# A change to a kernel

A Trainium2 kernel in raw Bass. Each change is traced through the code before it is run; then its result is given, and at the end why.

## The inputs

From the reference program:

~~~python
D_MODEL = 2048
BATCH = 1
SEQ = 256
DEPTH = 2
HEAD_DIM = 128
N_SLOTS = D_MODEL // HEAD_DIM
N_EVEN = (DEPTH + 1) // 2
N_ODD = DEPTH // 2
NSA_HEADS = 8
NSA_GROUPS = 2
NSA_HPG = NSA_HEADS // NSA_GROUPS
CMP_BLOCK = 32
CMP_STRIDE = 16
CMP_HIDDEN = 256
SEL_BLOCK = 64
SEL_TOP_N = 16
WINDOW = 512
MLA_HEADS = 8
MLA_Q_RANK = 512
MLA_KV_RANK = 256
MLA_NOPE = 128
MLA_ROPE = 64
MLA_V = 128
DSA_HEADS = 16
DSA_KV_HEADS = 4
IDX_HEADS = 16
IDX_DIM = 64
IDX_ROPE = 32
DSA_TOPK_MAX = 256
REL_BUCKETS = 32
REL_MAX_DIST = 128
FFN_HIDDEN = 4096
CONV_WIDTH = 3
ROPE_THETA = 10000.0
EPS = 1e-6
Q_BLOCK = 128
NEG = -1e30
FORCE = 1e9
EVEN_COLS = NSA_HEADS * HEAD_DIM + 6 * NSA_GROUPS * HEAD_DIM + 3 * NSA_HEADS + MLA_Q_RANK + MLA_KV_RANK + MLA_ROPE
EVEN_OUT = NSA_HEADS * HEAD_DIM + MLA_HEADS * MLA_V
ODD_COLS = DSA_HEADS * HEAD_DIM + 2 * DSA_KV_HEADS * HEAD_DIM + IDX_HEADS * IDX_DIM + IDX_DIM + IDX_HEADS
ODD_OUT = DSA_HEADS * HEAD_DIM
~~~

The reference program's inputs, by name, type and shape:

~~~text
x: float32 [1, 256, 2048]
c: float32 [1, 2048]
rel_bias: float32 [32, 16]
ada_w: float32 [2, 2, 2048, 6144]
ada_b: float32 [2, 2, 6144]
norm_g: float32 [2, 2, 2048]
ev_w_in: float32 [1, 2048, 3416]
ev_w_out: float32 [1, 2048, 2048]
nsa_qk_g: float32 [1, 2, 128]
cmp_pe: float32 [1, 2, 32, 128]
cmp_w1: float32 [1, 2, 4096, 256]
cmp_b1: float32 [1, 2, 256]
cmp_w2: float32 [1, 2, 256, 128]
cmp_b2: float32 [1, 2, 128]
mla_q_norm_g: float32 [1, 512]
mla_kv_norm_g: float32 [1, 256]
mla_w_uq: float32 [1, 512, 1536]
mla_w_ukv: float32 [1, 256, 2048]
mla_nope_g: float32 [1, 2, 128]
mla_rope_g: float32 [1, 2, 64]
od_w_in: float32 [1, 2048, 4176]
od_w_out: float32 [1, 2048, 2048]
dsa_qk_g: float32 [1, 2, 128]
ffn_w_up: float32 [2, 2048, 8192]
ffn_conv_w: float32 [2, 3, 8192]
ffn_conv_b: float32 [2, 8192]
ffn_w_down: float32 [2, 4096, 2048]
~~~

## The kernel

This version passes the check below. Parts that the changes do not touch are left out, as marked.

~~~python
import math
from contextlib import ExitStack, contextmanager
import numpy as np
import concourse.bass as bass
from concourse import mybir
F32 = mybir.dt.float32
F32R = mybir.dt.float32r
ALU = mybir.AluOpType
ACT = mybir.ActivationFunctionType
AX_X = mybir.AxisListType.X
P = 128
D = 2048
S = 256
ST = S // P
KT = D // P
# ... lines 16 to 22 left out
NCMP = S // CMP_STRIDE - 1
# ... lines 24 to 26 left out
EPS, NEG = 1e-6, -1e30
TAKEN = -3e38
E_Q, E_KV, E_GATE = 0, NSA_H * HD, NSA_H * HD + 6 * NSA_G * HD
E_CQ = E_GATE + 3 * NSA_H
E_CKV, E_KPE = E_CQ + Q_RANK, E_CQ + Q_RANK + KV_RANK
# ... lines 32 to 37 left out
O_COLS = O_IW + IDX_H
NB = 512
UK = 2
RING = 4
UNIT = UK * NB
ROWS = {}
# ... lines 44 to 99 left out
        self.handle, self.n = handle, 0
class Lane:
# ... lines 102 to 107 left out
    def after(self):
        if self.last is not None:
            self.eng.wait_ge(self.last[0].handle, self.last[1])
    @contextmanager
    def loop(self, start, end, per, tail):
        base = {s: s.n for s in per}
        assert base[tail] > 0
        self.after()
        with self.eng.Fori(start, end) as i:
            for s, k in per.items():
                s.n = base[s] + (i - start) * k
            self.last = (tail, tail.n)
            yield i
        for s, k in per.items():
            s.n = base[s] + k * (end - start)
        self.last = (tail, tail.n)
NATIVE = ("cmp", "uq", "ukv")
AHEAD = 3
def weight_plan():
    at, native, plan, skipped = 0, 0, {}, {}
# ... lines 128 to 133 left out
def trunk_program(nc, x, c, rel_bias, ada_w, ada_b, norm_g, ev_w_in, ev_w_out, nsa_qk_g, cmp_pe, cmp_w1, cmp_b1,
# ... lines 135 to 140 left out
    PAIRS_BEFORE = {(0, "in"): 0, (0, "out"): 8, (1, "in"): 16, (1, "out"): 24,
                    (2, "in"): 40, (2, "out"): 48, (3, "in"): 56, (3, "out"): 64}
    ctx = ExitStack()
    with ctx:
        def sb(name, shape, dt=F32):
            return ctx.enter_context(nc.sbuf_tensor(name, shape, dt))
        def sem(name):
            return ctx.enter_context(nc.semaphore(name))
        def sig(name):
            return Signal(sem(name))
        x_sb = sb("x_sb", [P, ST, D])
        with nc.sbuf_tensor("hT", [P, KT, S], F32) as hT:
# ... lines 153 to 155 left out
        acc = sb("acc", [P, 3, D])
        aring = sb("aring", [P, 2, D])
        ring_hi = sb("ring_hi", [P, RING, UNIT], F32R)
        with nc.sbuf_tensor("ring", [P, RING, UNIT], F32) as ring:
            pass
        ring_lo = sb("ring_lo", [P, RING, UNIT], F32R)
        con = sb("con", [P, C_COLS])
        prm = sb("prm", [P, PRM])
# ... lines 164 to 173 stand in the diff
        sm = sb("sm", [P, 3, 2])
        rw = sb("rw", [P, 3, 2])
        cbias = sb("cbias", [P, ST, NCMP, NSA_H])
        gs = sb("gs", [P, 3])
        NORMED = ST * O_COLS
        SPLIT = NORMED + ST * D
        def layout(*tensors):
            with ExitStack() as region:
                return [region.enter_context(nc.sbuf_tensor(*t)) for t in tensors]
        wide, side, kT, kpT, qT, knT, qpT, L, PT = layout(
            ("wide", [P, NORMED], F32),
            ("side", [P, 7168], F32),
            ("kT", [P, 4, S], F32), ("kpT", [ROPE, S], F32), ("qT", [P, 2, S], F32), ("knT", [P, 2, S], F32),
# ... lines 187 to 192 stand in the diff
                                   ("act_hi", [P, FT, S], F32R))
        _, cbuf, sgate, rtmp = layout(("below_cbuf", [P, SPLIT + KT * S], F32),
# ... lines 195 to 204 left out
        xn = side[:, 0:ST * D].rearrange("p (t n) -> p t n", t=ST)
# ... lines 206 to 236 left out
            return 4 * (u // 2) + 3 + u % 2
        params_in = sem("params_in")
# ... lines 239 to 245 stand in the diff
        pe_s, act_s, dve_s, pool_s = sig("pe_s"), sig("act_s"), sig("dve_s"), sig("pool_s")
        ada_used = sig("ada_used")
        acc_clear = sig("acc_clear")
        cols_done = sig("cols_done")
        hi_ok, lo_ok = sig("hi_ok"), sig("lo_ok")
# ... lines 251 to 253 left out
        cs_ok, ones_ok = sig("cs_ok"), sig("ones_ok")
        modc_ok = sig("modc_ok")
        xsq, xsd, xn_ok = sig("xsq"), sig("xsd"), sig("xn_ok")
# ... lines 257 to 260 left out
        res_out = sig("res_out")
        up_conv, up_silu, up_pair = sig("up_conv"), sig("up_silu"), sig("up_pair")
        cw_ok, gconv = sig("cw_ok"), sig("gconv")
# ... lines 264 to 276 left out
        def _(sp):
            def row_load(r, at, src):
                n = src.shape[0]
                sp.dma_start(rows[at:at + n, r, :], src).then_inc(rows_in, 16)
# ... lines 281 to 294 left out
            for dst, src in ((con[:, :], k_con), (hot, k_hot), (negrow, k_neg), (tbl, rel_bias),
# ... lines 296 to 298 left out
                sp.dma_start(dst, src).then_inc(params_in, 16)
            sp.dma_start(x_sb[:, :, :], x.rearrange("o (t p) n -> p (o t) n", p=P)).then_inc(x_in, 16)
            def unit(idx, u, src, dst):
                if not (isinstance(idx, int) and idx < RING):
                    sp.wait_ge(unit_used.handle, idx - (RING - 1))
                sp.dma_start(dst, src).then_inc(landed[u % RING], 16)
            def matrix(first, w, units, c0, n, idx_extra=0):
                for u in range(units):
                    g = first + u
                    src = wsrc(w, u * UK, UK, c0, n).rearrange("(k p) n -> p k n", p=P)
# ... lines 309 to 344 left out
            for b in range(4):
                sp.wait_ge(res_out.handle, 3 * 4 + b + 1)
# ... lines 347 to 396 stand in the diff
        EV_UNITS += [("mla", h) for h in range(MLA_H)]
        OD_UNITS = [("dsa", h) for h in range(DSA_H)]
# ... lines 399 to 418 left out
        EVA, ODA = Att("ev", EV_UNITS), Att("od", OD_UNITS)
        LAG = 2
        S_B, T_B, O_B, Q_B = 0, 2, 4, 6
# ... lines 422 to 430 left out
        def pe_attention(pe, lane, att):
            units, qh = att.units, att.qh
            def queries(n):
# ... lines 434 to 438 left out
                if q >= (1 if kind == "mla" else 2):
                    pe.wait_ge(att.q_ok.handle, q if kind == "mla" else q - 1)
# ... lines 441 to 450 left out
            def logits(n):
                q, b = qh[n], S_B + n % 2
                kind, h = units[n]
                pe.wait_ge(att.q_ok.handle, q + 1)
                if n >= 2:
                    pe.wait_ge(att.l_ok.handle, n - 1)
# ... lines 457 to 474 left out
            def output(n):
                kind, h = units[n]
                b = T_B + n % 2
                pe.wait_ge(att.w_ok.handle, n + 1)
                if n >= 2:
                    pe.wait_ge(att.pt_ok.handle, n - 1)
# ... lines 481 to 489 left out
            def values(n):
# ... lines 491 to 493 left out
                if first and q >= 2:
                    pe.wait_ge(att.o_out.handle, q - 1)
                pe.wait_ge(att.pt_ok.handle, n + 1)
# ... lines 497 to 500 left out
                else:
# ... lines 502 to 505 left out
                    late = ps[:, O_B + q % 2, P:S]
# ... lines 507 to 524 left out
        def _(pe):
            lane = Lane(pe)
            def wait_unit(u, extra=0):
                pe.wait_ge(landed[u % RING], extra * 4 + 16 * (u // RING + 1))
# ... lines 529 to 546 left out
                ins = nc.tensor.matmul(ps[:, b, :], con[:, C_FLIP:C_FLIP + P], wide[:, b * 512:(b + 1) * 512], start=True, stop=True)
            lane.done(ins, flipped)
# ... lines 549 to 563 stand in the diff
                        pe.wait_ge((hT_act if b % 2 == 0 else hT_dve).handle, 8 * n + 2 * ((b - 4) // 2 + 1))
                    for k in range(2):
                        for t in range(ST):
                            ins = nc.tensor.transpose(ps[:, 4 + b % 4, k * S + t * P:k * S + (t + 1) * P],
                                                      xn[:, t, (2 * b + k) * P:(2 * b + k + 1) * P], ident)
                    lane.done(ins, xT)
            h_parts = ((lambda k: hT_hi[:, k, :]), (lambda k: hT_lo[:, k, :]))
            act_parts = ((lambda k: act_hi[:, k, :]), (lambda k: act_lo[:, k, :]))
            def rows_block(name, first, units, n, bank, left, extra=0, pairs_before=None):
                for u in range(units):
# ... lines 574 to 576 left out
                    else:
                        pe.wait_ge(lo_ok.handle, extra + nth(name, first + u))
# ... lines 579 to 594 left out
            def in_proj(name, n, pairs, cols, seen):
# ... lines 596 to 598 left out
                with pe.Fori(1, pairs) as i:
                    for b in range(2):
                        pe.wait_ge(proj_out.handle, i * 2 + (seen + b - 1))
                        rows_block(name, 8 * b, 8, NB, 2 * b, h_parts, i * 16)
                unit_used.n = base + (pairs - 1) * 16
# ... lines 604 to 610 stand in the diff
            def out_side(name, n, units, left):
                rows_block(name, 0, units, NB, 0, left, pairs_before=PAIRS_BEFORE[n, "out"])
                if n % 2 == 1:
                    pe.wait_ge(up_pair.handle, 32 * (n // 2 + 1))
                gate_rows(n)
                rows_block(name, units, units, NB, 2, left)
                for b in range(2):
                    pe.wait_ge(res_out.handle, 4 * n + 1 + b)
                    rows_block(name, units * (2 + b), units, NB, 2 * b, left)
            def up(name, f):
                def one_pass(i):
                    for s in range(2):
                        if f > 0 or not isinstance(i, int):
                            pe.wait_ge(up_pair.handle, i * 8 + (32 * f + 4 * s - 4))
                        for gv in range(2):
                            for u in range(8):
                                at = 16 * s + 8 * gv + u
                                g = PLAN[name] + at
                                pe.wait_ge(lo_ok.handle, i * 32 + nth(name, at))
                                if isinstance(i, int) and at < 8:
                                    pe.wait_ge(h_lo.handle, PAIRS_BEFORE[2 * f + 1, "in"] + u + 1)
                                w_hi, w_lo = (r[:, g % RING, :].rearrange("p (k n) -> p k n", k=UK) for r in (ring_hi, ring_lo))
                                for k in range(UK):
                                    for q in range(4):
                                        o = ps[:, 4 * s + 2 * gv + q // 2, (q % 2) * S:(q % 2 + 1) * S]
                                        hi, lo = (w[:, k, q * P:(q + 1) * P] for w in (w_hi, w_lo))
                                        start, stop = u == 0 and k == 0 and q % 2 == 0, u == 7 and k == UK - 1
                                        kt = u * UK + k
                                        nc.tensor.matmul(o, hi, hT_hi[:, kt, :], start=start, stop=False, skip_group_check=True)
                                        nc.tensor.matmul(o, hi, hT_lo[:, kt, :], start=False, stop=False, skip_group_check=True)
                                        ins = nc.tensor.matmul(o, lo, hT_hi[:, kt, :], start=False, stop=stop,
                                                               skip_group_check=True)
                                lane.done(ins, unit_used)
# ... lines 644 to 646 left out
            def even_mixer():
# ... lines 648 to 659 left out
                for b in range(3):
# ... lines 661 to 664 left out
                    for k in range(2):
                        col = (E_CQ + (2 * b + k) * P) if b < 2 else E_CKV + k * P
# ... lines 667 to 709 left out
                pe.wait_ge(EVA.o_out.handle, NSA_H + MLA_H)
            def odd_mixer():
# ... lines 712 to 742 left out
                pe_attention(pe, lane, ODA)
                pe.wait_ge(ODA.o_out.handle, DSA_H)
# ... lines 745 to 752 stand in the diff
                    out_side("ev_out", n, 8, h_parts)
                elif n == 2:
# ... lines 755 to 757 left out
                else:
                    up(f"up{n // 2}", n // 2)
                    pe.wait_ge(up_pair.handle, 32 * (n // 2) + 28)
                    out_side(f"down{n // 2}", n, 16, act_parts)
        @block.scalar
        def _(act):
            lane = Lane(act)
            def run(sig_, out_, in_, f, chain=False, **kw):
                if chain:
                    lane.after()
# ... lines 768 to 777 stand in the diff
            act.wait_ge(flipped.handle, 1)
            for b in range(8):
                run(bias_ok, bias[:, 2 * b:2 * b + 2, :], ps[:, b, :].rearrange("p (h s) -> p h s", h=2), ACT.Copy)
            def high(name, u, extra=0, w=UNIT):
                g = PLAN[name] + u
                act.wait_ge(landed[g % RING], extra * 4 + 16 * (g // RING + 1))
                run(hi_ok, ring_hi[:, g % RING, 0:w], ring[:, g % RING, 0:w], ACT.Copy)
            def highs(name, u0, u1, extra=0, w=UNIT):
# ... lines 786 to 799 stand in the diff
                        act.wait_ge(xT.handle, 8 * n + b + 1)
                        for k in range(2):
                            kt = 2 * b + k
                            run(hT_act, hT[:, kt, :], ps[:, 4 + b % 4, k * S:(k + 1) * S], ACT.Identity,
                                bias=modc[:, 0, kt:kt + 1], scale=modc[:, 1, kt:kt + 1])
                        act.wait_ge(hT_act.handle, hT_act.n)
                    else:
                        act.wait_ge(hT_dve.handle, 8 * n + b + 1)
                    run(h_hi, hT_hi[:, 2 * b:2 * b + 2, :], hT[:, 2 * b:2 * b + 2, :], ACT.Copy)
# ... lines 809 to 828 left out
            def out_side(name, n, units, next_name):
                for u in range(units):
                    if n % 2 == 1:
                        act.wait_ge(up_pair.handle, 32 * (n // 2) + turns_for(u))
# ... lines 833 to 837 left out
                    else:
                        run(h_hi, hT_hi[:, 2 * u:2 * u + 2, :], hT[:, 2 * u:2 * u + 2, :], ACT.Copy)
                        if u >= AHEAD:
                            high(name, u)
                highs(name, units, units + AHEAD)
# ... lines 843 to 849 stand in the diff
                run(sig_, scr[:, 0:width], src, ACT.Square, chain=True, scale=width ** -0.5, accum_out=st[:, col:col + 1])
            def attention(att):
                units, qh = att.units, att.qh
                def queries(n):
                    if n >= len(units) or n not in att.first_of:
                        return
                    q = qh[n]
                    kind, h = units[n]
                    act.wait_ge(att.q_raw.handle, q + 1)
                    if q >= 2:
                        act.wait_ge(att.s_ok.handle, att.last_of[q - 2] + 1)
                    bank = Q_B if kind == "mla" else Q_B + q % 2
                    if kind == "mla":
                        run(None, qpT[:, q % 2, :], ps[0:ROPE, Q_B + 1, 0:S], ACT.Copy, scale=(HD + ROPE) ** -0.5)
                        run(None, knT[:, q % 2, :], ps[:, Q_B, S:2 * S], ACT.Copy, scale=prm[:, ROWS["nope_g"][0] + 1:ROWS["nope_g"][0] + 2])
                    g = {"dsa": 1, "mla": 2}.get(kind, 0)
                    run(att.q_ok, qT[:, q % 2, :], ps[:, bank, 0:S], ACT.Copy, scale=gs[:, g:g + 1])
                def exps(n):
                    kind, h = units[n]
                    act.wait_ge(att.l_ok.handle, n + 1)
                    for t, off, nk in ((1, 0, S), (0, S, P)):
                        if kind == "cmp":
                            off, nk = t * NCMP, NCMP
                        run(att.p_ok if t == 0 else None, L[:, n % 3, off:off + nk], L[:, n % 3, off:off + nk], ACT.Exp,
                            bias=nmx[:, n % 3, t:t + 1], accum_out=sm[:, n % 3, t:t + 1])
                def probs(n):
                    kind, h = units[n]
                    act.wait_ge(att.t_ok.handle, n + 1)
                    if n >= 2:
                        act.wait_ge(att.o_ok.handle, n - 1)
                    if kind == "cmp":
                        run(att.pt_ok, PT[0:NCMP, n % 2, 0:S], ps[0:NCMP, T_B + n % 2, 0:S], ACT.Copy)
                    else:
                        run(att.pt_ok, PT[:, n % 2, :], ps[:, T_B + n % 2, 0:3 * P], ACT.Copy)
                queries(0)
                for n in range(len(units) + LAG):
                    queries(n + 1)
                    if n < len(units):
                        exps(n)
                    if n >= LAG:
                        probs(n - LAG)
            def even_mixer():
# ... lines 892 to 904 left out
                for b in range(2):
                    run(ek_ok, kT[:, 2 * b:2 * b + 2, :], ps[:, 4 + b, :].rearrange("p (k s) -> p k s", k=2), ACT.Copy,
                        scale=prm[:, ROWS["nsa_g"][0] + 1:ROWS["nsa_g"][0] + 2])
                for b in range(3):
                    act.wait_ge(ek_T.handle, 3 + b)
                    for k in range(2):
                        col = ROWS["qn_g"][0] + 2 * b + k
# ... lines 912 to 914 left out
                for a in range(2):
                    act.wait_ge(unit_used.handle, PLAN["cmp"] + 8 * (a + 1))
                    for hc in range(2):
                        col = ROWS["b1"][0] + 2 * a + hc
                        run(hid_ok, hid[:, a, hc, :], ps[:, 2 * a + hc, 0:NSA_G * NCMP], ACT.Gelu_apprx_tanh, bias=prm[:, col:col + 1])
                act.wait_ge(kc_T.handle, 1)
                for g in range(NSA_G):
                    run(kc_sq, scr[0:NCMP, g * HD:(g + 1) * HD], ps[0:NCMP, 4, g * HD:(g + 1) * HD], ACT.Square, scale=HD ** -0.5,
                        accum_out=st[0:NCMP, 60 + g:61 + g])
# ... lines 924 to 931 left out
                for t in range(ST):
                    for h in range(MLA_H):
                        q0 = h * (HD + ROPE)
                        for j, (src, wd) in enumerate(((qf[:, t, q0:q0 + HD], HD), (qf[:, t, q0 + HD:q0 + HD + ROPE], ROPE),
                                                       (kvf[:, t, h * 2 * HD:h * 2 * HD + HD], HD))):
                            run(mla_sq, msq[:, 0:wd], src, ACT.Square, chain=True, scale=wd ** -0.5,
                                accum_out=st[:, 24 * t + 8 * j + h:24 * t + 8 * j + h + 1])
# ... lines 939 to 944 left out
                act.wait_ge(EVA.o_out.handle, NSA_H + MLA_H)
            def odd_mixer():
# ... lines 947 to 952 left out
                for b in range(2):
                    run(dk_ok, kT[:, 2 * b:2 * b + 2, :], ps[:, 4 + b, :].rearrange("p (k s) -> p k s", k=2), ACT.Copy,
                        scale=prm[:, ROWS["dsa_g"][0] + 1:ROWS["dsa_g"][0] + 2])
# ... lines 956 to 970 left out
                act.wait_ge(ODA.o_out.handle, DSA_H)
            def up_tile(f, before, r, s, extra=0):
                q, b = BANK_TURNS[r], r % 2
                if not (isinstance(extra, int) and f == 0 and before < 2):
                    act.wait_ge(up_pair.handle, extra + (32 * f + before - 1))
# ... lines 976 to 979 left out
                act.wait_ge(gconv.handle, extra + (32 * f + before + 1))
                run(up_silu, sgate[:, b, :], cbuf[:, b, 0, :], ACT.Silu)
            def up(name, f):
                def one_pass(i):
                    for s in range(2):
                        first = isinstance(i, int) and s == 0
                        for u in range(16):
                            if not (first and u < AHEAD):
                                high(name, 16 * s + u, i * 32)
                            if not first and u % 3 == 2 and u < 12:
                                if u == 2:
                                    act.wait_ge(cw_ok.handle, i * 4 + (16 * f + 2 * s))
                                    act.wait_ge(unit_used.handle, i * 32 + (PLAN[name] + 16 * s))
                                up_tile(f, 4 * s - 4 + u // 3, u // 3, 1 - s, i * 8)
# ... lines 994 to 997 left out
                act.wait_ge(cw_ok.handle, 16 * (f + 1))
# ... lines 999 to 1014 left out
        def _(dve):
            lane = Lane(dve)
            v = nc.vector
            def put(ins, sig_=None):
                lane.done(ins, sig_ if sig_ is not None else dve_s)
# ... lines 1020 to 1025 left out
            put(v.tensor_tensor(cbias[:, :, :, :].rearrange("p t j h -> p (t j) h"),
                                ps[:, 3, 0:ST * NCMP * NSA_H].rearrange("p (a h) -> p a h", h=NSA_H),
                                con[:, C_CMASK:C_VALID].unsqueeze(2).broadcast_to([P, ST * NCMP, NSA_H]), ALU.add), cb_ok)
            lane.after()
# ... lines 1030 to 1065 stand in the diff
                put(v.tensor_tensor(ring_lo[:, g, 0:w], ring[:, g, 0:w], ring_hi[:, g, 0:w].bitcast(F32), ALU.subtract), lo_ok)
            def lows(name, u0, u1, extra=0, w=UNIT):
                for u in range(u0, u1):
                    low(name, u, extra, w)
# ... lines 1070 to 1075 left out
            def modulate(n):
                dve.wait_ge(cols_done.handle, n + 1)
# ... lines 1078 to 1081 left out
                before = PAIRS_BEFORE[n, "in"]
                for b in range(1, 8, 2):
                    dve.wait_ge(xT.handle, 8 * n + b + 1)
                    for k in range(2):
                        kt = 2 * b + k
                        put(v.tensor_scalar(hT[:, kt, :], ps[:, 4 + b % 4, k * S:(k + 1) * S], modc[:, 1, kt:kt + 1],
                                            modc[:, 0, kt:kt + 1], ALU.mult, ALU.add), hT_dve)
                    if b > 1:
# ... lines 1090 to 1095 stand in the diff
                dve.wait_ge(unit_used.handle, PLAN[name] + units * (b + 1))
                cols = slice(b * NB, (b + 1) * NB)
# ... lines 1098 to 1103 left out
            def out_side(name, n, units, next_name):
                before = PAIRS_BEFORE[n, "out"]
                for u in range(units):
# ... lines 1107 to 1110 left out
                    if u >= AHEAD:
                        low(name, u)
# ... lines 1113 to 1154 stand in the diff
                put(v.tensor_tensor(a, x1, cos, ALU.mult))
                put(v.tensor_tensor(b, x2, sin, ALU.mult))
                put(v.tensor_tensor(c_, x1, sin, ALU.mult))
                put(v.tensor_tensor(d_, x2, cos, ALU.mult))
                lane.after()
                put(v.tensor_tensor(x1, a, b, ALU.subtract))
# ... lines 1161 to 1167 stand in the diff
                    dve.wait_ge(att.s_ok.handle, n + 1)
                    if n >= 3:
                        dve.wait_ge(att.t_ok.handle, n - 2)
                    lane.after()
                    src = ps[:, S_B + n % 2, :]
# ... lines 1173 to 1187 left out
                def weights(n):
                    kind, h = units[n]
                    dve.wait_ge(att.p_ok.handle, n + 1)
# ... lines 1191 to 1193 left out
                    if kind in ("cmp", "slc", "win"):
                        col = E_GATE + 3 * h + ("cmp", "slc", "win").index(kind)
# ... lines 1196 to 1202 left out
                def output(n):
# ... lines 1204 to 1206 left out
                    dve.wait_ge(att.o_ok.handle, n + 1)
                    put(v.tensor_copy(hT[:, q, :], ps[:, O_B + q % 2, 0:S]), att.o_out)
                for n in range(len(units) + 5):
                    if n < len(units):
                        logits(n)
                    if 0 <= n - 1 < len(units):
# ... lines 1213 to 1218 stand in the diff
                dve.wait_ge(ev_sq.handle, 31)
                put(v.reciprocal(st[:, 0:30], st[:, 0:30]))
# ... lines 1221 to 1237 left out
                for a in range(2):
                    for g in range(NSA_G):
                        for hh in range(2):
                            src = ps[:, 6 + a, g * S + 16 * hh:g * S + 16 * hh + 240].rearrange("p (j l) -> p j l", l=16)
# ... lines 1242 to 1251 left out
                put(v.reciprocal(st[0:NCMP, 60:62], st[0:NCMP, 60:62]))
                lane.after()
# ... lines 1254 to 1261 stand in the diff
                put(v.reciprocal(st[:, 0:48], st[:, 0:48]))
                lane.after()
                for t in range(ST):
# ... lines 1265 to 1275 left out
                    tmp = [L[:, :, :].rearrange("p b s -> p (b s)")[:, j * 256:(j + 1) * 256].rearrange("p (h d) -> p h d", h=MLA_H)
                           for j in range(4)]
# ... lines 1278 to 1284 stand in the diff
                for t in range(ST):
                    iq3 = od[:, t, O_IQ:O_IK].rearrange("p (h d) -> p h d", h=IDX_H)
# ... lines 1287 to 1328 left out
                        put(v.match_replace(work, m8, cur, TAKEN))
                        cur = work
# ... lines 1331 to 1337 stand in the diff
                for gv in range(2):
                    for tap in range(2):
# ... lines 1340 to 1345 left out
                dve.wait_ge(up_silu.handle, extra + (32 * f + before + 1))
                lane.after()
# ... lines 1348 to 1365 stand in the diff
                        put(v.tensor_copy(cw_now[:, s, 0:3, :, :], cw4[:, :, :, four(i, 8, 4 * s)]), cw_ok)
                        put(v.tensor_copy(cw_now[:, s, 3, :, :], cb3[:, :, four(i, 8, 4 * s)]), cw_ok)
                        for u in range(16):
                            if not (first and u < AHEAD):
                                low(name, 16 * s + u, i * 32)
                            if not first and u % 3 == 2 and u < 12:
# ... lines 1372 to 1388 stand in the diff
                    even_mixer()
                    out_side("ev_out", n, 8, "up0")
# ... lines 1391 to 1410 left out
~~~

## The check

Each version is built for the chip and then run in the instruction-level simulator with its race detector on. The run must end, and the outputs must be finite and agree with the reference within bounds. A version can fail by a data race, a semaphore race, a deadlock, NaN or inf, wrong values, a read of memory that it has not written, or a refusal by the build. The simulator fills memory that was never written with NaN and refuses most reads of bytes that still belong to an earlier tile.

## Change 1, to the kernel above

~~~diff
--- before.py
+++ after.py
@@ -164,10 +164,10 @@
         ropeg = sb("ropeg", [P, 2 * ROPE])
         ones = sb("ones", [P, P])
         cs = sb("cs", [P, KT])
-        cs_now = sb("cs_now", [P, 4])
+        cs_now = sb("cs_now", [P, 6])
         cw_now = sb("cw_now", [P, 2, 4, 2, 4])
         modc = sb("modc", [P, 2, KT])
-        xst = sb("xst", [P, 2])
+        xst = sb("xst", [P, 4, ST])
         st = sb("st", [P, 64])
         mx = sb("mx", [P, 3, 2])
         nmx = sb("nmx", [P, 3, 2])
@@ -187,6 +187,7 @@
             ("qpT", [ROPE, 2, S], F32),
             ("L", [P, 3, 3 * P], F32),
             ("PT", [P, 2, 3 * P], F32))
+        _, first_ring = layout(("below_first_ring", [P, NORMED + 7168], F32), ("first_ring", [P, 2, D], F32))
         _, hT_hi = layout(("below_hT_hi", [P, SPLIT], F32), ("hT_hi", [P, KT, S], F32R))
         actF, = layout(("actF", [P, FT * S], F32))
         act_lo, _, act_hi = layout(("act_lo", [P, FT, S], F32R), ("below_act_hi", [P, NORMED - FT * S], F32),
@@ -239,7 +240,7 @@
         x_in = sem("x_in")
         rows_in = sem("rows_in")
         landed = [sem(f"landed{s}") for s in range(RING)]
-        ada_landed = [sem(f"ada_landed{s}") for s in range(2)]
+        ada_landed = [sem(f"ada_landed{s}") for s in range(4)]
         toep_out, toep_in, out_stored = sem("toep_out"), sem("toep_in"), sem("out_stored")
         acc_bias = sem("acc_bias")
         unit_used = sig("unit_used")
@@ -347,50 +348,61 @@
                 sp.dma_start(out.rearrange("o (t p) n -> p (o t) n", p=P)[:, :, b * NB:(b + 1) * NB],
                              x_sb[:, :, b * NB:(b + 1) * NB]).then_inc(out_stored, 16)
             sp.wait_ge(out_stored, 64)
-        GROUPS = [(-1, (0, 1)), (0, (2, 0, 1)), (1, (2, 0, 1)), (2, (2, 0, 1)), (3, (2,))]
-        def sub_of(g, third):
-            return g if third == 2 else g + 1
-        def first_ada(g):
-            return {-1: 0, 0: 32, 1: 80, 2: 128, 3: 176}[g]
+        FIRST_MOD = 2 * KT
+        MOD_PASSES = (3, 4, 4, 4)
+        ONE, TWO = [(0, 1, 0), (1, 1, 0)], [(0, 2, 0), (1, 2, 0), (0, 2, 1), (1, 2, 1)]
+        GATE4 = [(2, 4, k) for k in range(4)]
+        MOD_PASS = (GATE4 + ONE, GATE4 + TWO, GATE4 + ONE, GATE4)
+        MOD_REST = ([(2, k) for k in range(12, KT)] + [(t, k) for k in range(3, KT) for t in (0, 1)],
+                    [(t, k) for k in range(8, KT) for t in (0, 1)],
+                    [(t, k) for k in range(4, KT) for t in (0, 1)], [])
+        GATE_UNITS = (3 * 6 + 4, 4 * 8, 4 * 6, KT)
+        def first_mod(n):
+            return FIRST_MOD + 3 * KT * n
+        def mod_slot(m):
+            if m < FIRST_MOD:
+                return (aring[:, m % 4, :] if m % 4 < 2 else first_ring[:, m % 4 - 2, :]), ada_landed[m % 4], m // 4
+            return aring[:, m % 2, :], ada_landed[m % 2], FIRST_MOD // 4 + (m - FIRST_MOD) // 2
+        CLEARED = (2, 5, 8, 11, 12)
         @block.gpsimd
         def _(pool):
             lane = Lane(pool)
             lane.done(nc.gpsimd.memset(ones[:, :], 1.0), ones_ok)
-            n_bias = 0
-            for g, thirds in GROUPS:
-                if g >= 0:
-                    if len(thirds) > 1:
-                        pool.wait_ge(cols_done.handle, g + 1)
-                    if g > 0:
-                        pool.wait_ge(res_out.handle, 4 * g)
+            def clear(n, thirds):
                 for t in thirds:
                     lane.done(nc.gpsimd.memset(acc[:, t, :], 0.0), acc_clear)
                 lane.after()
                 for t in thirds:
-                    n = sub_of(g, t)
-                    pool.dma_start(acc[0:1, t, :], ada_b[n // 2, n % 2:n % 2 + 1, t * D:(t + 1) * D]).then_inc(acc_bias, 16)
-                    n_bias += 1
-                k = len(thirds)
-                per = 2 * k
-                def units(i, skip=0):
-                    for j in range(per):
-                        kk, t = divmod(j, k)
-                        n = sub_of(g, thirds[t])
-                        m = first_ada(g) + j
-                        if not (isinstance(i, int) and m < 2):
-                            pool.wait_ge(ada_used.handle, i * per + (m - 1))
-                        row = i * (2 * P) + kk * P
-                        w = ada_w[n // 2, n % 2]
-                        src = w[row:row + P, thirds[t] * D:(thirds[t] + 1) * D] if isinstance(row, int) \
-                            else w[bass.ds(row, P), thirds[t] * D:(thirds[t] + 1) * D]
-                        pool.dma_start(aring[:, j % 2, :], src).then_inc(ada_landed[j % 2], 16)
-                if g < 0:
-                    units(0)
-                    with pool.Fori(1, KT // 2) as i:
-                        units(i)
-                else:
-                    with pool.Fori(0, KT // 2) as i:
-                        units(i)
+                    m = n if t == 2 else n + 1
+                    pool.dma_start(acc[0:1, t, :], ada_b[m // 2, m % 2:m % 2 + 1, t * D:(t + 1) * D]).then_inc(acc_bias, 16)
+            def load(m, n, t, k, extra=0):
+                slot, landed_, _ = mod_slot(m)
+                slots = 4 if m < FIRST_MOD else 2
+                if not (isinstance(extra, int) and m < slots):
+                    pool.wait_ge(ada_used.handle, extra + (m - slots + 1))
+                l = n if t == 2 else n + 1
+                w = ada_w[l // 2, l % 2]
+                src = w[k * P:(k + 1) * P, t * D:(t + 1) * D] if isinstance(k, int) else w[bass.ds(k * P, P), t * D:(t + 1) * D]
+                pool.dma_start(slot, src).then_inc(landed_, 16)
+            clear(-1, (0, 1))
+            def first_pass(i):
+                for j in range(4):
+                    load(j, -1, j % 2, i * 2 + j // 2, i * 4)
+            first_pass(0)
+            with pool.Fori(1, KT // 2) as i:
+                first_pass(i)
+            for n in range(4):
+                if n < 3:
+                    pool.wait_ge(cols_done.handle, n + 1)
+                if n > 0:
+                    pool.wait_ge(res_out.handle, 4 * n)
+                clear(n, (2, 0, 1) if n < 3 else (2,))
+                per = len(MOD_PASS[n])
+                with pool.Fori(0, MOD_PASSES[n]) as i:
+                    for j, (t, step, k) in enumerate(MOD_PASS[n]):
+                        load(first_mod(n) + j, n, t, i * step + k, i * per)
+                for j, (t, k) in enumerate(MOD_REST[n]):
+                    load(first_mod(n) + per * MOD_PASSES[n] + j, n, t, k)
         EV_UNITS = []
         for h in range(NSA_H):
             EV_UNITS += [("cmp", h), ("slc", h), ("win", h)]
@@ -549,15 +561,15 @@
             pe.wait_ge(bias_ok.handle, 8)
             def modulation(n):
                 pe.wait_ge(ones_ok.handle, 1)
-                pe.wait_ge(ada_used.handle, first_ada(n - 1) + (32 if n == 0 else 48))
+                pe.wait_ge(ada_used.handle, first_mod(n))
                 for t in range(2):
                     for j in range(KT):
                         ins = nc.tensor.matmul(ps[:, 7, t * KT + j:t * KT + j + 1], acc[:, t, j * P:(j + 1) * P], ones[:, 0:1],
                                                start=True, stop=True)
                 lane.done(ins, cols_done)
-            def normed(n):
+            def normed(n, banks):
                 pe.wait_ge(xn_ok.handle, 2 * (n + 1))
-                for b in range(8):
+                for b in banks:
                     if b == 3:
                         pe.wait_ge(modc_ok.handle, 2 * (n + 1))
                     if b >= 4:
@@ -604,7 +616,7 @@
                 pe.wait_ge(proj_out.handle, seen + 2 * pairs - 1)
                 rows_block(name, 16 * pairs, 8, cols - 2 * pairs * NB, 0, h_parts)
             def gate_rows(n):
-                pe.wait_ge(ada_used.handle, first_ada(n) + (48 if n < 3 else 16))
+                pe.wait_ge(ada_used.handle, first_mod(n) + GATE_UNITS[n])
                 for j in range(4):
                     ins = nc.tensor.matmul(ps[:, 4 + j, :], ones[:, :], acc[:, 2, j * NB:(j + 1) * NB], start=True, stop=True)
                 lane.done(ins, gate_red)
@@ -745,8 +757,12 @@
             for n in range(4):
                 if n > 0:
                     pe.wait_ge(gate_ok.handle, 4 * n)
-                modulation(n)
-                normed(n)
+                if n > 0:
+                    modulation(n)
+                normed(n, range(3))
+                if n == 0:
+                    modulation(n)
+                normed(n, range(3, 8))
                 if n == 0:
                     in_proj("ev_in", n, 3, E_COLS, 0)
                     even_mixer()
@@ -768,10 +784,17 @@
                 ins = nc.scalar.activation(out_, in_, f, **kw)
                 if sig_ is not None:
                     lane.done(ins, sig_)
+            def x_squares(b):
+                for t in range(ST):
+                    run(xsq, sgate[:, :, :].rearrange("p b s -> p (b s)"), x_sb[:, t, b * NB:(b + 1) * NB], ACT.Square, chain=True,
+                        scale=D ** -0.5, accum_out=xst[:, b, t:t + 1])
             act.wait_ge(prm_ok.handle, 4)
             run(cs_ok, cs[:, :], prm[:, ROWS["c"][0]:ROWS["c"][0] + KT], ACT.Silu)
             act.wait_ge(rev_ok.handle, 1)
             act.dma_start(toeplitz, rev).then_inc(toep_out, 16)
+            act.wait_ge(x_in, 16)
+            for b in range(4):
+                x_squares(b)
             act.wait_ge(toep_out, 16)
             act.dma_start(wide[:, 0:SLOTS * S].rearrange("p (h s) -> p h s", h=SLOTS),
                           bass.AP(toeplitz.tensor, 0, [[1, P], [REV, SLOTS], [1, S]])).then_inc(toep_in, 16)
@@ -786,14 +809,11 @@
                 for u in range(u0, u1):
                     high(name, u, extra, w)
             def normed(n):
-                if n == 0:
-                    act.wait_ge(x_in, 16)
-                else:
+                if n > 0:
                     act.wait_ge(res_out.handle, 4 * n)
-                for t in range(ST):
-                    run(xsq, xn[:, t, :], x_sb[:, t, :], ACT.Square, scale=D ** -0.5, accum_out=xst[:, t:t + 1])
+                    x_squares(3)
                 act.wait_ge(xsd.handle, 2 * n + 1)
-                run(xsq, xst[:, :], xst[:, :], ACT.Sqrt)
+                run(xsq, xst[:, 0, :], xst[:, 0, :], ACT.Sqrt)
                 act.wait_ge(modc_ok.handle, 2 * (n + 1))
                 for b in range(8):
                     if b % 2 == 0:
@@ -843,7 +863,12 @@
                 act.wait_ge(gate_red.handle, n + 1)
                 for j in range(4):
                     run(gate_ok, acc[:, 2, j * NB:(j + 1) * NB], ps[:, 4 + j, :], ACT.Copy)
-                highs(name, units + AHEAD, 4 * units)
+                highs(name, units + AHEAD, units + AHEAD + 5)
+                for b in range(3):
+                    if n < 3:
+                        act.wait_ge(res_out.handle, 4 * n + b + 1)
+                        x_squares(b)
+                    highs(name, (b + 1) * units + AHEAD + 5, min((b + 2) * units + AHEAD + 5, 4 * units))
                 if next_name is not None:
                     highs(next_name, 0, AHEAD)
             def squares(sig_, col, src, width):
@@ -1030,36 +1055,51 @@
             for j, (name, sc) in enumerate((("nsa_g", HD ** -0.5), ("dsa_g", HD ** -0.5), ("nope_g", (HD + ROPE) ** -0.5))):
                 put(v.tensor_scalar(gs[:, j:j + 1], prm[:, ROWS[name][0]:ROWS[name][0] + 1], sc, None, ALU.mult))
             dve.wait_ge(cs_ok.handle, 1)
-            def ada_unit(j, thirds, m0, extra, col):
-                m = m0 + j
-                dve.wait_ge(ada_landed[m % 2], extra * 8 + 16 * (m // 2 + 1))
-                lane.after()
-                t = thirds[j % len(thirds)]
-                put(v.scalar_tensor_tensor(acc[:, t, :], aring[:, m % 2, :], col, acc[:, t, :], ALU.mult, ALU.add), ada_used)
-            def ada_group(g, thirds):
-                dve.wait_ge(acc_clear.handle, {-1: 2, 0: 5, 1: 8, 2: 11, 3: 12}[g])
-                dve.wait_ge(acc_bias, 16 * {-1: 2, 0: 5, 1: 8, 2: 11, 3: 12}[g])
-                k = len(thirds)
-                with lane.loop(0, KT // 2, {ada_used: 2 * k, dve_s: 1}, ada_used) if ada_used.n > 0 else first_loop(k) as i:
+            def mod_unit(m, t, col, extra=0):
+                slot, landed_, before = mod_slot(m)
+                dve.wait_ge(landed_, extra * (4 if m < FIRST_MOD else 8) + 16 * (before + 1))
+                lane.after()
+                put(v.scalar_tensor_tensor(acc[:, t, :], slot, col, acc[:, t, :], ALU.mult, ALU.add), ada_used)
+            def sums_cleared(n):
+                dve.wait_ge(acc_clear.handle, CLEARED[n + 1])
+                dve.wait_ge(acc_bias, 16 * CLEARED[n + 1])
+            def first_sums():
+                sums_cleared(-1)
+                def one_pass(i):
                     lane.after()
-                    put(v.tensor_copy(cs_now[:, 0:2], cs[:, bass.ds(i * 2, 2)]))
-                    for j in range(2 * k):
-                        ada_unit(j, thirds, first_ada(g), i * (2 * k), cs_now[:, j // k:j // k + 1])
-            @contextmanager
-            def first_loop(k):
-                put(v.tensor_copy(cs_now[:, 0:2], cs[:, 0:2]))
-                for j in range(2 * k):
-                    ada_unit(j, (0, 1), 0, 0, cs_now[:, j // k:j // k + 1])
-                with lane.loop(1, KT // 2, {ada_used: 2 * k, dve_s: 1}, ada_used) as i:
-                    yield i
+                    put(v.tensor_copy(cs_now[:, 0:2], cs[:, 0:2] if isinstance(i, int) else cs[:, bass.ds(i * 2, 2)]))
+                    for j in range(4):
+                        mod_unit(j, j % 2, cs_now[:, j // 2:j // 2 + 1], i * 4)
+                one_pass(0)
+                with lane.loop(1, KT // 2, {ada_used: 4, dve_s: 1}, ada_used) as i:
+                    one_pass(i)
+            def loop_cs(n, i):
+                k = len(MOD_PASS[n]) // 2 - 2
+                lane.after()
+                for at, c_ in ((0, 4), (4, k)):
+                    if c_ > 0:
+                        put(v.tensor_copy(cs_now[:, at:at + c_], cs[:, 0:c_] if isinstance(i, int) else cs[:, bass.ds(i * c_, c_)]))
+            def loop_unit(n, j, i):
+                t, _, k = MOD_PASS[n][j]
+                at = k if t == 2 else 4 + k
+                mod_unit(first_mod(n) + j, t, cs_now[:, at:at + 1], i * len(MOD_PASS[n]))
+            rest_at = [0] * 4
+            def rest_unit(n):
+                j = rest_at[n]
+                if j < len(MOD_REST[n]):
+                    t, k = MOD_REST[n][j]
+                    mod_unit(first_mod(n) + len(MOD_PASS[n]) * MOD_PASSES[n] + j, t, cs[:, k:k + 1])
+                    rest_at[n] += 1
             def normed(n):
-                dve.wait_ge(xsq.handle, 3 * n + 2)
-                put(v.tensor_scalar(xst[:, :], xst[:, :], EPS, None, ALU.add), xsd)
-                dve.wait_ge(xsq.handle, 3 * n + 3)
-                put(v.reciprocal(xst[:, :], xst[:, :]), xsd)
-                lane.after()
-                put(v.tensor_scalar(xn[:, 0, :], x_sb[:, 0, :], xst[:, 0:1], None, ALU.mult), xn_ok)
-                put(v.tensor_scalar(xn[:, 1, :], x_sb[:, 1, :], xst[:, 1:2], None, ALU.mult), xn_ok)
+                dve.wait_ge(xsq.handle, 9 * n + 8)
+                put(v.tensor_tensor(xst[:, 0:2, :], xst[:, 0:2, :], xst[:, 2:4, :], ALU.add))
+                lane.after()
+                put(v.scalar_tensor_tensor(xst[:, 0, :], xst[:, 0, :], EPS, xst[:, 1, :], ALU.add, ALU.add), xsd)
+                dve.wait_ge(xsq.handle, 9 * n + 9)
+                put(v.reciprocal(xst[:, 0, :], xst[:, 0, :]), xsd)
+                lane.after()
+                put(v.tensor_scalar(xn[:, 0, :], x_sb[:, 0, :], xst[:, 0, 0:1], None, ALU.mult), xn_ok)
+                put(v.tensor_scalar(xn[:, 1, :], x_sb[:, 1, :], xst[:, 0, 1:2], None, ALU.mult), xn_ok)
             def low(name, u, extra=0, w=UNIT):
                 g = (PLAN[name] + u) % RING
                 dve.wait_ge(hi_ok.handle, extra + nth(name, u))
@@ -1090,6 +1130,8 @@
                         low_hT(before, b - 2)
                     low_hT(before, b - 1)
                 low_hT(before, 7)
+            def due(u, units, per):
+                return (u + 1) * per // units > u * per // units
             def residual(name, n, units, b):
                 if b == 0:
                     dve.wait_ge(gate_ok.handle, 4 * (n + 1))
@@ -1113,42 +1155,41 @@
                     if n % 2 == 1 and u % 2 == 1 and u < 8:
                         q = BANK_TURNS[u // 2]
                         up_tile(n // 2, 28 + u // 2, u // 2, 1, actF[:, (28 + q) * S:(29 + q) * S])
-                lows(name, units, units + AHEAD + 2)
+                late = len(MOD_REST[n]) - rest_at[n]
+                def more(u0, u1):
+                    for u in range(u0, u1):
+                        low(name, u)
+                        if due(u - units, 5 * units // 2, late):
+                            rest_unit(n)
+                more(units, units + AHEAD + 2)
                 residual(name, n, units, 0)
-                lows(name, units + AHEAD + 2, 2 * units + AHEAD)
+                more(units + AHEAD + 2, 2 * units + AHEAD)
                 residual(name, n, units, 1)
-                lows(name, 2 * units + AHEAD, 3 * units + AHEAD)
+                more(2 * units + AHEAD, 3 * units + AHEAD)
                 residual(name, n, units, 2)
-                lows(name, 3 * units + AHEAD, 4 * units)
+                more(3 * units + AHEAD, 4 * units)
                 if next_name is not None:
                     lows(next_name, 0, AHEAD)
                 residual(name, n, units, 3)
-            def due(u, units, per):
-                return (u + 1) * per // units > u * per // units
             def in_proj(name, n, pairs, cols):
-                thirds, m0, per = (2, 0, 1), first_ada(n), 12
-                dve.wait_ge(acc_clear.handle, {0: 5, 2: 11}[n])
-                dve.wait_ge(acc_bias, 16 * {0: 5, 2: 11}[n])
+                per = len(MOD_PASS[n])
+                sums_cleared(n)
                 def one_pass(i):
-                    lane.after()
-                    put(v.tensor_copy(cs_now[:, 0:4], cs[:, 0:4] if isinstance(i, int) else cs[:, bass.ds(i * 4, 4)]))
+                    loop_cs(n, i)
                     j = 0
                     for u in range(16):
                         if not (isinstance(i, int) and u < AHEAD):
                             low(name, u, i * 16)
                         if due(u, 16, per):
-                            ada_unit(j, thirds, m0, i * per, cs_now[:, j // 3:j // 3 + 1])
+                            loop_unit(n, j, i)
                             j += 1
                 one_pass(0)
-                with lane.loop(1, pairs, {dve_s: 1, lo_ok: 16, ada_used: per}, ada_used) as i:
+                with lane.loop(1, pairs, {dve_s: 2, lo_ok: 16, ada_used: per}, ada_used) as i:
                     one_pass(i)
-                j = per * pairs
                 for u in range(8):
                     low(name, 16 * pairs + u, w=UK * (cols - 2 * pairs * NB))
-                    if j < 3 * KT - LATE and due(u, 8, 3 * KT - LATE - per * pairs):
-                        ada_unit(j, thirds, m0, 0, cs[:, j // 3:j // 3 + 1])
-                        j += 1
-            LATE = 6
+                    if u % 2 == 1 and rest_at[n] < GATE_UNITS[n] - per * pairs:
+                        rest_unit(n)
             def rotate(x1, x2, cos, sin, tmp, sig_):
                 a, b, c_, d_ = tmp
                 lane.after()
@@ -1161,7 +1202,7 @@
                 put(v.tensor_tensor(x2, c_, d_, ALU.add), sig_)
             def scale_heads(x3, r, heads, sig_):
                 put(v.tensor_tensor(x3, x3, r.unsqueeze(2).broadcast_to([P, heads, x3.shape[2]]), ALU.mult), sig_)
-            def attention(att, out_slot):
+            def attention(att, n_sub, every):
                 units, qh = att.units, att.qh
                 def logits(n):
                     kind, h = units[n]
@@ -1213,6 +1254,8 @@
                         weights(n - 1)
                     if 0 <= n - 4 < len(units):
                         output(n - 4)
+                    if n % every == every - 1:
+                        rest_unit(n_sub)
             def even_mixer():
                 dve.wait_ge(ev_sq.handle, 30)
                 put(v.tensor_scalar(st[:, 0:30], st[:, 0:30], EPS, None, ALU.add), ev_var)
@@ -1254,8 +1297,6 @@
                 for g in range(NSA_G):
                     put(v.tensor_scalar(kc[:, g * HD:(g + 1) * HD], ps[0:NCMP, 4, g * HD:(g + 1) * HD], st[0:NCMP, 60 + g:61 + g],
                                         None, ALU.mult), kc_ok)
-                for j in range(3 * KT - LATE, 3 * KT):
-                    ada_unit(j, (2, 0, 1), first_ada(0), 0, cs[:, j // 3:j // 3 + 1])
                 dve.wait_ge(mla_sq.handle, 48)
                 put(v.tensor_scalar(st[:, 0:48], st[:, 0:48], EPS, None, ALU.add), mla_var)
                 dve.wait_ge(mla_sq.handle, 49)
@@ -1278,7 +1319,7 @@
                     rotate(q3[:, :, HD:HD + H2], q3[:, :, HD + H2:HD + ROPE], cos, sin, tmp, mla_nrm)
                 lows("ev_out", 0, AHEAD)
                 dve.wait_ge(bias_ok.handle, 8)
-                attention(EVA, None)
+                attention(EVA, 0, 3)
             def odd_mixer():
                 Hf = IDX_ROPE // 2
                 dve.wait_ge(proj_out.handle, 16)
@@ -1331,7 +1372,7 @@
                 lane.after()
                 put(v.tensor_scalar(selm, iwk, TAKEN / 2, NEG, ALU.is_gt, ALU.mult))
                 lows("od_out", 0, AHEAD)
-                attention(ODA, None)
+                attention(ODA, 2, 3)
             def up_tile(f, before, r, s, dst, extra=0):
                 q, b = BANK_TURNS[r], r % 2
                 dve.wait_ge(up_conv.handle, extra + (32 * f + before + 1))
@@ -1348,18 +1389,14 @@
                 put(v.tensor_tensor(dst, sgate[:, b, :], cbuf[:, b, 1, :], ALU.mult), up_pair)
             def up(name, f):
                 n = 2 * f + 1
-                thirds = (2, 0, 1) if n < 3 else (2,)
-                k = 4 * len(thirds)
+                per = len(MOD_PASS[n])
                 cw4 = prm[:, CW_COL + f * 6 * FT:CW_COL + (f + 1) * 6 * FT].rearrange("p (j g t) -> p j g t", j=3, g=2)
                 cb3 = prm[:, CB_COL + f * 2 * FT:CB_COL + (f + 1) * 2 * FT].rearrange("p (g t) -> p g t", g=2)
-                count = {1: 8, 3: 12}[n]
-                dve.wait_ge(acc_clear.handle, count)
-                dve.wait_ge(acc_bias, 16 * count)
+                sums_cleared(n)
                 def four(i, step, at):
                     return slice(at, at + 4) if isinstance(i, int) else bass.ds(i * step + at, 4)
                 def one_pass(i):
-                    lane.after()
-                    put(v.tensor_copy(cs_now[:, 0:4], cs[:, four(i, 4, 0)]))
+                    loop_cs(n, i)
                     j = 0
                     for s in range(2):
                         first = isinstance(i, int) and s == 0
@@ -1372,17 +1409,19 @@
                                 at = 4 * s - 4 + BANK_TURNS[u // 3]
                                 dst = actF[:, at * S:(at + 1) * S] if isinstance(i, int) else actF[:, bass.ds(i * (8 * S) + at * S, S)]
                                 up_tile(f, 4 * s - 4 + u // 3, u // 3, 1 - s, dst, i * 8)
-                            if due(u, 16, k // 2):
-                                ada_unit(j, thirds, first_ada(n), i * k, cs_now[:, j // len(thirds):j // len(thirds) + 1])
+                            if due(u, 16, per // 2):
+                                loop_unit(n, j, i)
                                 j += 1
                 one_pass(0)
-                with lane.loop(1, 4, {dve_s: 1 + 8 * 3, cw_ok: 4, gconv: 8, up_pair: 8, lo_ok: 32, ada_used: k}, ada_used) as i:
+                with lane.loop(1, 4, {dve_s: (2 if n < 3 else 1) + 8 * 3, cw_ok: 4, gconv: 8, up_pair: 8, lo_ok: 32, ada_used: per}, ada_used) as i:
                     one_pass(i)
                 lows(f"down{f}", 0, AHEAD)
-            ada_group(-1, (0, 1))
+            normed(0)
+            first_sums()
             lows("ev_in", 0, AHEAD)
             for n in range(4):
-                normed(n)
+                if n > 0:
+                    normed(n)
                 modulate(n)
                 if n == 0:
                     in_proj("ev_in", n, 3, E_COLS)
~~~

### Trace

1. Hunks in order.
- `cs_now` becomes [P,6] and `xst` becomes [P,4,ST].
- `first_ring` [P,2,D] is laid over the shared region at offset NORMED+7168.
- `ada_landed` has four semaphores.
- Pool: clears, loads and the unit order are rewritten (`first_mod`, `mod_slot`, `MOD_PASS`, `MOD_REST`).
- PE: `modulation`'s threshold is rewritten and `gate_rows` gets new thresholds. `normed` is split into banks 0..2 and 3..7, with `modulation(0)` between.
- Act: `x_squares(b)` writes `sgate` and `xst`. It runs at the start, in `out_side`, and in `normed`.
- DVE: `mod_unit`, `first_sums`, `loop_cs`, `loop_unit` and `rest_unit` are new. `normed` sums four partials and `normed(0)` moves ahead of the first sums. Rest units go into `in_proj`, `attention` and `out_side`.

2. Unit counts.
For n=0, 3 passes of 6 give 18. `MOD_REST[0]` holds 4 gate units and 13·2=26 others, so 18+30=48.
For n=1, 4·8+16=48. For n=2, 4·6+24=48. For n=3, 4·4=16.
`first_mod` gives 32, 80, 128, 176, which agrees.
Gate k in n=0: i·4+k reaches 11 and the rest supplies 12..15. Thirds 0 and 1 take k=0..2 in the loop, and the rest starts at 3. No row is lost.

3. Are all the units issued on DVE?
In `in_proj` for n=0, `due(u,16,6)` fires 6 times a pass. Odd u in the tail gives 4 rest units, where `rest_at < 22-18` stops.
Attention has 24+8 units, so 37 trips with every=3, giving 12. That leaves 14; `due(u-units,20,14)` fires all 14 by index 19, and `more` runs to index 23.
For n=2, attention has 21 trips and gives 7. The 17 left fit in 20. For n=1, 16 fit in 40.
Gate thresholds: 22 at n=0 is met by 18+4, before PE needs it. 32 and 24 are met by the passes, as is 16.

4. Landing counts.
First phase, m=3, trip 0: slot `first_ring[:,1,:]`, wait 16·(0+1). Trip i adds i·4·4=16i. Trip 7 waits 128.
Then m=32 uses `aring` slot 0 with before=8, wait 144, the ninth load there. Inside a pass of `per` units, each of two slots receives per/2 loads, so extra·8 is right for 6, 8 and 4.
Pool at m=32 waits `ada_used` ≥ 31, past m=28, the last reader of slot 0. At m=33 it waits 32. No slot is overwritten early, and no two loads share a semaphore in flight without a use between.

5. Loop bookkeeping.
`loop_cs` makes two copies when per is 6 or 8 (k=1, 2) and one when per is 4. `dve_s: 2` and `(2 if n < 3 else 1) + 8 * 3` agree. The first loop makes one copy, and `dve_s: 1` agrees. `cs_now` index 4+k reaches 5, within six columns.

6. Norm counts.
At n=0, eight squares and then one Sqrt: DVE waits 8, then 9. Later, three `x_squares` in `out_side` give 6 and `normed` gives 2 more, so 9n+8 holds. Columns 0..1 plus 2..3, then row 0 + EPS + row 1, make the full sum of four. The Sqrt follows `xsd` ≥ 2n+1, and `xn_ok` still reaches 2(n+1).
Does moving `normed(0)` lock anything? DVE holds for Act's Sqrt. Act holds for `flipped` from PE, which hangs on the Toeplitz DMAs and `rev_ok`, signalled before this on DVE in the printed order of setup; the exact line is left out. PE's `normed(0, range(3))` needs only `xn_ok`, and bank 7 (b=3) waits `modc_ok`. No cycle appears.

7. Where does `first_ring` lie?
O_COLS = 2048+1024+1024+64+16 = 4176, so NORMED = 8352 elements. `first_ring` starts at 8352+7168=15520, and its slots are 15520..17568 and 17568..19616.
The layouts all start from one base, since each ExitStack closes before the next opens. Overlapping names are `kT` onward up to part of `PT`, `hT_hi` at 12448..16544, and the `cbuf` group.
`hT_hi` is first written after `modc_ok`, which follows `cols_done`, which follows `ada_used` ≥ 32. That closes `hT_hi`. The attention buffers are written later still.

8. The `cbuf` group: `below_cbuf` has SPLIT + KT*S = 12448+4096 = 16544 elements. Then come `cbuf`, `sgate` and `rtmp`.
The shape line is left out, but `cbuf[:, b, 0, :]` and `cbuf[:, b, 1, :]` meet `sgate[:, b, :]` in elementwise operations with a destination of S columns, and b is 0 or 1. That makes `cbuf` 2·2·256=1024 elements, so `sgate` starts at 17568. The rearranged `sgate` takes an NB=512 input, so it covers 17568..18080.
That is the head of `first_ring[:, 1, :]`. `sgate` would have to start 3072 elements past `cbuf`'s start to miss the ring, which its use does not suggest.

9. Who touches those bytes at the start?
Act: `act.wait_ge(x_in, 16)`, then four `x_squares`, each with two Squares whose main output is `sgate`. Before them Act waits only on `prm_ok`, `rev_ok` and its own `cs_ok` chain.
Pool: after `clear(-1, (0, 1))`, `first_pass(0)` issues m=0..3. For m=3, `isinstance(extra, int) and m < slots` skips the wait, and `pool.dma_start(slot, src)` writes 17568..19616.
Does anything order the two? The DMA does not wait for `xsq`, and Act never waits for `ada_landed[3]`. DVE waits `xsq` ≥ 8 before reading the slot, which orders Act before the read, but not Act against the DMA's write. If the load lands first, the squares replace 512 columns of ada weights; otherwise the two writes interleave. The Trainium skill says unsynced concurrent access to one memory is a real hazard, and only the completion semaphore shows a DMA has landed.
Later trips are ordered: m=7 waits `ada_used` ≥ 4, after DVE passed `xsq`. So the conflict is on trip 0.

10. Later use of `sgate` as scratch.
In `out_side` for odd n, `x_squares(0)` follows `res_out` ≥ 4n+1, after all 32 `up_pair`, so the last gate product has read `sgate`. For even n no tile uses it then, and `hT_hi` ends below it. Attention buffers share the bytes, but the wait on the last `o_out` precedes. These hold.

11. Weighing: counts, thresholds, slots and norm sums agree. The fault met first is the write-write conflict between the Pool-issued load of m=3 and Act's Square output in `sgate`, with no semaphore between them on any schedule. Stale or spoiled weights would follow from it, but the race detector should meet the unordered pair first. The forecast is a data race. What remains open is the unseen shape of `cbuf`.

Verdict before the run: it fails with a data race (chance of passing: 10 in 100).

### Result

The version failed with a data race.

~~~text
RaceCondition: Single-core race (core 0)
WRITE(sgate) without proper synchronization with prior op WRITE(first_ring) that updates ada_landed3 to 16, but this WRITE only waited on ada_landed3 >= 0. The prior op is SDMA packets on SWDGE queue 0 (qPoolDynamic) engines 0,1,2,3,4,5,6,7,8,9,10,11,12,13,14,15 (#5 on engine 0).
Prior Instruction I-1815 :  PL DMACopy out=[dt.float32@first_ring_set+2048:[[4096, 128], [1, 2048]]] in=[dt.float32@in_ada_w_set+788480:[[6144, 128], [1, 2048]]] queue=qPoolDynamic mode=Copy oob_is_err=True cce_op=AluOpType.bypass single_packet=False ant_dge_precooked=False  update:S[ada_landed3]+=16
Current Instruction I-10930 : ACT Activation wait:S[cs_ok]>=1 out=[dt.float32@sgate_set:[[512, 128], [1, 512]], dt.float32@xst_set:[[8, 128], [1, 1]]] in=[dt.float32@x_sb_set:[[4096, 128], [1, 512]], 0, 0.02209708691207961, 0] func=ActivationFunctionType.Square  update:S[xsq]++1
~~~

## Trying a fix

Step 9 found this fault. I-1815 is the Pool load of m=3 into `first_ring[:, 1, :]` (offset 2048, `ada_landed3` to 16). I-10930 is a Square in `x_squares`, 512 columns into `sgate`, waiting only on `cs_ok`. The repair tried here is to order trip 0's load after all eight squares.

~~~diff
--- before.py
+++ after.py
@@ -388,4 +388,6 @@
             def first_pass(i):
                 for j in range(4):
+                    if j == 3 and isinstance(i, int):
+                        pool.wait_ge(xsq.handle, 8)
                     load(j, -1, j % 2, i * 2 + j // 2, i * 4)
             first_pass(0)
~~~

The load of m=3 now follows all eight squares; later loads already follow `ada_used`, and DVE needs `xsq` 9 before the first sum anyway. The Sqrt's ninth increment follows the counted eight, so the new wait is safe. Pool has issued its clears, biases and m=0 to 2 before it waits, so no printed cycle appears. What remains is a second overlap of `first_ring` with a setup buffer on a left-out line, which the run reached no verdict on. Chance of passing: 77 in 100.

The patched version passed the check.

The patched version passed, which confirms the missing order and that the Pool wait locks nothing; it was not run on a chip. It cures the fault: all eight squares write `sgate`, so the wait for 8 is no more than needed. What is given up is the early start of the first m=3 load, which can no longer run beside those squares or beside the setup that Act waits for before them; the four slots and the early squares stay. The run met no fault from a second overlap on a left-out line, which the try had left open, and the printed code shows no other place to mend.

## Why change 1 failed

The rule comes from the message's "without proper synchronization": an overlapping write must be ordered after the earlier DMA has completed, by a wait for its semaphore for instance, or the DMA must be ordered after that write. DVE's wait for the squares orders the slot's reader, not its two writers. Before the change there was no `first_ring`, and the squares wrote `xn`.

A chip could be harmed (not run): if the load lands before the squares, they replace modulation weights that DVE then reads.

The trace in hindsight. The forecast was right, by the true cause. Step 9 decided it, with step 8 placing the buffers. One false phrase stands in step 9: "otherwise the two writes interleave". If the squares finish before the load writes, the load lands whole and the weights are right; interleaving is only one case.

Step 7's list of overlapping names is incomplete: `act_hi` starts at `NORMED` and, with `FT` = 4096/128 = 32, covers 8352 to 16544, so it also overlaps the first slot of `first_ring`. It holds the high parts of the gate products of the later feed-forward layers, so it adds no conflict.

Step 8 inferred `cbuf`'s size from its use; the message settles the overlap and the 512-element row of `sgate`, though not `cbuf`'s shape. Step 6 rested partly on left-out setup lines; the pass of the patched version bears out that no cycle forms there.

To carry over. When a buffer filled by DMA is laid over a shared region, or a scratch write to that region is moved earlier, compute the byte ranges of the aliases and check that each load, above all a slot's first, unwaited one, is ordered against every overlapping write, not only against the slot's reader.
